# A change to a kernel

A Trainium2 kernel in Tile. Each change is traced through the code before it is run; then its result is given, and at the end why.

## The inputs

From the reference program:

~~~python
D_MODEL = 1024
BATCH = 1
SEQ = 256
DEPTH = 2
CHUNK = 64
Q_BLOCK = 128
NORM_EPS = 1e-6
RWKV_HEADS = 8
RWKV_HEAD_DIM = 64
RWKV_WIDTH = RWKV_HEADS * RWKV_HEAD_DIM
DECAY_LORA = 64
ICLR_LORA = 64
GATE_LORA = 128
DECAY_SCALE = math.exp(-0.5)
LNX_EPS = 64e-5
MLA_HEADS = 8
Q_LORA = 384
KV_LORA = 256
QK_NOPE = 64
QK_ROPE = 32
V_HEAD = 64
ROPE_THETA = 10000.0
D_FF = 2816
N_EXPERTS = 8
TOP_K = 2
D_FF_EXPERT = 3584
N_DENSE = (DEPTH + 1) // 2
N_MOE = DEPTH // 2
SHIFT_SIZES = (RWKV_WIDTH, RWKV_WIDTH, RWKV_WIDTH, DECAY_LORA, ICLR_LORA, GATE_LORA)
REST_SIZES = (Q_LORA, KV_LORA, QK_ROPE, D_MODEL, D_MODEL)
SHIFT_WIDTH = sum(SHIFT_SIZES)
IN_WIDTH = SHIFT_WIDTH + sum(REST_SIZES)
HEAD_DIM = 64
A_HEADS = 8
IDX_HEADS = 4
IDX_DIM = 64
TOPK_MAX = 256
B_HEADS = 4
B_VDIM = 2 * HEAD_DIM
D_A = A_HEADS * HEAD_DIM
D_B = B_HEADS * B_VDIM
FFN_HIDDEN = -(-8 * D_MODEL // (3 * 256)) * 256
EPS = 1e-6
DENSE_Q_BLOCK = 128
SPARSE_Q_BLOCK = 32
POS_OFFSET_MAX = 4096
def setup_inputs(seed=0):
    out = dict(first_inputs(seed))
    for name, value in second_inputs(seed + 1).items():
        if name != "x":
            out[name + "_2"] = value
    return out
def setup_inputs(seed=0):
    import zlib
    import numpy as np
    out = dict(_drawn_inputs(seed))
    spreads = {}
    factors = {'a0': 3.275,
     'k_k': 4.222,
     'lnx_g': 3.534,
     'lnx_b': 4.752,
     'q_norm': 7.506,
     'kv_norm': 3.501,
     'router_b': 3.096,
     'a_q_norm_2': 8.0,
     'a_k_norm_2': 8.0,
     'idx_k_norm_2': 3.684,
     'b_q_norm_2': 4.416,
     'b_k_norm_2': 4.991,
     'b_subln_2': 3.488}
    for name, (base, spread) in spreads.items():
        noise = np.random.default_rng([zlib.crc32(name.encode()), seed]).standard_normal(out[name].shape)
        drawn = base * np.exp(spread * noise) if base else spread * noise
        out[name] = __import__('jax').numpy.asarray(drawn.astype(out[name].dtype))
    for name, factor in factors.items():
        out[name] = (out[name] * factor).astype(out[name].dtype)
    return out
~~~

## The kernel

This version passes the check below. Parts that the changes do not touch are left out, as marked.

~~~python
import math
from collections import namedtuple
from contextlib import ExitStack, contextmanager
from functools import partial
import numpy as np
import concourse.bass as bass
import concourse.tile as tile
from concourse import mybir
from concourse._compat import with_exitstack
F32 = mybir.dt.float32
F32R = mybir.dt.float32r
BF16 = mybir.dt.bfloat16
I32 = mybir.dt.int32
AF = mybir.ActivationFunctionType
OP = mybir.AluOpType
AX = mybir.AxisListType
PSUM = bass.MemoryType.PSUM
D = 1024
T = 256
DECAY_SCALE = math.exp(-0.5)
LNX_EPS = 64e-5
BANKS = {"mix1": (2, 3, 3), "moe": (2, 4, 2)}
# ... lines 23 to 28 stand in the diff
_COLS = []
def _col_layout():
    off, n = {}, 0
    for l in range(2):
        for name, k in (("tshift_mu", 14), ("w0", 4), ("a0", 4), ("k_k", 4), ("k_a", 4), ("r_k", 4),
                        ("lnx_g", 4), ("lnx_b", 4), ("norm_mix", 8), ("norm_ffn", 8), ("q_norm", 3),
# ... lines 35 to 44 left out
class Prog:
    def __init__(self, tc, I, out, ctx, dbg=None):
        self.tc, self.nc, self.I, self.out, self.ctx = tc, tc.nc, I, out, ctx
        self.dbg = dbg or (lambda *a: None)
        p = lambda name, bufs, **k: ctx.enter_context(tc.tile_pool(name=name, bufs=bufs, **k))
        self.cp = p("const", 1)
        self.sm = p("small", 4)
        self.dram = p("dram", 2, space=bass.MemoryType.DRAM)
        self.gatep = p("gate", 2)
        self.ada_pools = ctx.enter_context(ExitStack())
        self.awp = self.ada_pools.enter_context(tc.tile_pool(name="awp", bufs=3))
        self.accp = self.ada_pools.enter_context(tc.tile_pool(name="acc", bufs=1))
# ... lines 57 to 59 left out
        self.queue = [(p, l, j) for l in range(2) for j in range(2) for p in ("norm", "gate")]
        self.done, self.upto, self.running = set(), None, None
# ... lines 62 to 65 left out
    def phase(self, **bufs):
        old = dict(self.pools)
        with ExitStack() as ctx:
            for tag, n in bufs.items():
                self.pools[tag] = ctx.enter_context(self.tc.tile_pool(name=tag, bufs=n))
            yield
        self.pools = old
    @contextmanager
    def weights(self, unit, raw, hi, lo):
        with ExitStack() as ctx:
            self.unit = unit
            self.ring = [ctx.enter_context(self.tc.tile_pool(name=n, bufs=b))
                         for n, b in (("wraw", raw), ("whi", hi), ("wlo", lo))]
            yield
    @contextmanager
    def banks(self, a=3, b=3, c=2):
        with ExitStack() as ctx:
            self.pa, self.pb, self.pc = [ctx.enter_context(self.tc.tile_pool(name=n, bufs=k, space=PSUM))
                                         for n, k in (("pa", a), ("pb", b), ("pc", c))]
            yield
    def tl(self, tag, shape, name, dt=F32):
        return self.pools[tag].tile(shape, dt, name=name, tag=tag)
    def ps(self, pool=None):
        return (pool or self.pb).tile([128, 512], F32, name="psx", tag="ps")
    def fill(self):
        if self.running is None:
            if not self.queue or self.upto is None or self.upto in self.done:
                return
            self.running = self.queue.pop(0)
            self.steps = self.modulate(*self.running)
        if next(self.steps, True):
            self.done.add(self.running)
            self.running = None
    def need(self, key):
        if not self.done and self.running is None:
            self.queue = self.queue[self.queue.index(key):]
        upto, self.upto = self.upto, key
        while key not in self.done:
            self.fill()
        self.upto = upto
    def consts(self):
        nc, cp, I = self.nc, self.cp, self.I
        self.cols = self.const("cols", nc.scalar)
        self.x = cp.tile([128, 2, D], F32, name="x")
        self.silu_c = cp.tile([128, 8], F32, name="silu_c")
        nc.scalar.activation(self.silu_c, self.col("c"), AF.Silu)
        self.ident = self.const("k_ident", nc.scalar)
# ... lines 113 to 123 left out
        self.cos = self.rows = None
# ... lines 125 to 129 left out
    def masks(self):
        nc, cp, const = self.nc, self.cp, self.const
        self.identb = cp.tile([128, 128], BF16, name="identb")
        nc.vector.tensor_copy(self.identb, self.ident)
# ... lines 134 to 138 left out
        self.id64 = const("k_id64")
        self.sel_id = self.id64[:, None, :].to_broadcast([128, 8, 64])
# ... lines 141 to 147 left out
    def ropes(self):
        nc, cp, I = self.nc, self.cp, self.I
        if self.cos is not None:
            return
        with self.phase(e1=4):
            self.angles()
    def angles(self):
        nc, cp, I = self.nc, self.cp, self.I
        freq = self.sm.tile([128, 48], F32, name="freq", bufs=1)
# ... lines 157 to 159 left out
        pi = self.sm.tile([128, 2, 2], I32, name="pi", bufs=1)
        for i, name in enumerate(("positions", "positions_2")):
            nc.scalar.dma_start(pi[:, i], I[name].rearrange("(t p) -> p t", p=128))
        pf = self.sm.tile([128, 2, 2], F32, name="pf", bufs=1)
# ... lines 164 to 169 left out
        big = 12582912.0
        nc.vector.tensor_scalar(n, ang, 1.0 / (2 * math.pi), big, op0=OP.mult, op1=OP.add)
        nc.vector.tensor_scalar(n, n, big, None, op0=OP.subtract)
# ... lines 173 to 184 left out
    def wload(self, w, k0, nk, c0, n):
        nc = self.nc
        raw, hi, lo = [p.tile([128, self.unit], dt, name="w", tag="w")[:, :nk * n]
                       for p, dt in zip(self.ring, (F32, F32R, F32R))]
        r = lambda t: t.rearrange("p (k n) -> p k n", k=nk)
        nc.sync.dma_start(r(raw), w[k0 * 128:(k0 + nk) * 128, c0:c0 + n].rearrange("(k p) n -> p k n", p=128))
        with ExitStack() as after:
            if self.behind:
                after.enter_context(self.tc.issue_after(self.behind.pop()))
            nc.scalar.activation(hi, raw, AF.Copy)
            nc.vector.tensor_sub(lo, raw, hi.bitcast(F32))
        self.due += self.rate
        while self.due >= 1:
            self.due -= 1
            self.fill()
        return r(hi), r(lo)
    def three(self, o, a, b, first, last, **k):
        mm = self.nc.tensor.matmul
        mm(o, a[0], b[0], start=first, stop=False, **k)
        mm(o, a[0], b[1], start=False, stop=False, **k)
        mm(o, a[1], b[0], start=False, stop=last, **k)
    def product(self, o, a, b, first, last):
        if len(a) == 2:
            return self.three(o, a, b, first, last)
        self.nc.tensor.matmul(o, a[0], b[0], start=first, stop=False)
        self.nc.tensor.matmul(o, a[0], b[1], start=False, stop=last)
    def gemm_m(self, *a, **k):
        for _ in self.gemm_steps(*a, **k):
            pass
    def gemm_steps(self, x, w, kt, c0, n, evac, join=1):
        xh, xl = x
        ps = [self.ps(self.pa) for t in range(2)]
        step = min(kt, self.unit // n)
        loads = [(k0, min(step, kt - k0)) for k0 in range(0, kt, step)]
        for g in [loads[i:i + 1] for i in range(len(loads) - join)] + [loads[-join:]]:
            ws = [self.wload(w, k0, nk, c0, n) for k0, nk in g]
            for t in range(2):
                ts = slice(t * 128, t * 128 + 128)
                for (k0, nk), (wh, wl) in zip(g, ws):
                    for k in range(nk):
                        kk = k0 + k
                        h, l = xh[kk // 4][:, kk % 4, ts], xl[kk // 4][:, kk % 4, ts]
                        o = ps[t][:, :n]
                        self.three(o, (h, l), (wh[:, k], wl[:, k]), kk == 0, kk == kt - 1)
# ... lines 229 to 231 left out
    def gemm_s(self, x, w, c0, evac, pool=None):
        nc = self.nc
        xh, xl = x
        ps = self.ps(pool or self.pa)
        step = self.unit // 256
        for k0 in range(0, 8, step):
            wh, wl = self.wload(w, k0, step, c0, 256)
            for c in range(2):
                o = ps[:, c * T:c * T + T]
                cs = slice(c * 128, c * 128 + 128)
                for k in range(step):
                    kk = k0 + k
                    h, l = xh[kk // 4][:, kk % 4], xl[kk // 4][:, kk % 4]
                    self.three(o, (wh[:, k, cs], wl[:, k, cs]), (h, l), kk == 0 and c == 0, kk == 7,
# ... lines 246 to 251 left out
    def split(self, hi, lo, src, scale=1.0):
        nc = self.nc
        nc.scalar.activation(hi, src, AF.Copy, scale=scale)
        if scale == 1.0:
            nc.vector.tensor_sub(lo, src, hi.bitcast(F32))
        else:
            nc.vector.scalar_tensor_tensor(lo, src, scale, hi.bitcast(F32), op0=OP.mult, op1=OP.subtract)
    def split_T(self, x, t, src, nk, k0=0, scale=1.0):
        nc = self.nc
        ts = slice(t * 128, t * 128 + 128)
        for h in range(0, nk, 4):
            m = min(4, nk - h)
            ps = self.ps()
            for k in range(m):
                nc.tensor.transpose(ps[:, k * 128:k * 128 + 128], src[:, (h + k) * 128:(h + k) * 128 + 128], self.ident)
            i = (k0 + h) // 4
            self.split(x[0][i][:, :m, ts], x[1][i][:, :m, ts],
                       ps[:, :m * 128].rearrange("p (k n) -> p k n", k=m), scale)
    def modulate(self, part, l, j):
        nc, I = self.nc, self.I
        w = I["ada_w"][l * 2 + j].rearrange("(k p) n -> p k n", p=128)
        if part == "norm":
            m = self.sm.tile([128, 24], F32, name="adac", bufs=2)
        else:
            gate = self.gatep.tile([128, D], F32, name="gate")
        both, late = "aw" in self.pools, None
        for c0 in (0, D, 512, D + 512) if part == "norm" else (2 * D, 2 * D + 512):
            a = self.pools.get("ac", self.accp).tile([128, 512], F32, name="acc")
            pr = self.ps(self.pc) if both else None
            if part == "gate" and c0 == 2 * D:
                nc.sync.dma_start(gate, I["ada_b"][l * 2 + j:l * 2 + j + 1, 2 * D:].to_broadcast([128, D]))
            nk = 2 if both else 1
            for k0 in range(0, 8, nk):
                rv = self.pools.get("aw", self.awp).tile([128, nk, 512], F32, name="aw")
                nc.sync.dma_start(rv, w[:, k0:k0 + nk, c0:c0 + 512])
# ... lines 287 to 294 left out
                if k0 == 2 and late:
                    late()
                    late = None
                if k0 in (0, 2, 4) if both else k0 in (1, 3, 5):
                    yield
            def close(c0=c0, a=a, pr=None):
                ps = self.ps(self.pa)
                if part == "norm":
                    sl = slice(c0 // 128, c0 // 128 + 4)
                    for k in range(4):
                        ks = slice(k * 128, k * 128 + 128)
# ... lines 306 to 308 left out
                    nc.vector.tensor_tensor(m[:, sl], ps[:, :4], self.col("ada_b", l, j)[:, sl], op=OP.add)
                    if c0 >= D:
                        gs = slice(sl.start - 8, sl.stop - 8)
                        norm = self.col("norm_ffn" if j else "norm_mix", l)
                        nc.vector.scalar_tensor_tensor(m[:, 16:][:, gs], m[:, sl], 1.0, norm[:, gs], op0=OP.add, op1=OP.mult)
                else:
                    hs = slice(c0 - 2 * D, c0 - 2 * D + 512)
                    nc.tensor.matmul(ps, self.ones, a, start=True, stop=True)
                    nc.vector.tensor_tensor(gate[:, hs], gate[:, hs], ps, op=OP.add)
            if both:
                ar = self.tl("ar", [1, 512], "arow")
                nc.scalar.activation(ar, pr[:1], AF.Copy)
                late = partial(close, pr=ar)
            else:
                close()
            if c0 not in (D + 512, 2 * D + 512):
                yield
        if late:
            late()
# ... lines 328 to 347 left out
    def square(self, t, n):
        j = self.sm.tile([128, 512], BF16, name="junk", bufs=1)
        ns = slice(n * 512, n * 512 + 512)
# ... lines 351 to 372 left out
    def row(self, w):
        g = self.gatep.tile([128, D], F32, name="gate")
# ... lines 375 to 377 left out
        ps = self.ps(pool)
# ... lines 379 to 382 left out
    def normed_T(self, r, h, t, pool=None):
        nc = self.nc
        x = self.x[:, t, h * 512:h * 512 + 512]
        xs = self.tl("j2", [128, 512], "xs")
# ... lines 387 to 429 left out
    def tanh_gate(self, w, c0, h, tag="tg", steps=False):
# ... lines 431 to 438 left out
    def gated(self, m, g, x, w, mx=None):
        nc = self.nc
        for n in range(2):
            ns = slice(n * 512, n * 512 + 512)
# ... lines 443 to 461 left out
    def ahead(self, g):
        x = self.pair(8, "hn", "h")
        def half(t, n):
            ns, ts = slice(n * 512, n * 512 + 512), slice(t * 128, t * 128 + 128)
            xs = self.tl("xs", [128, 512], "xg")
# ... lines 467 to 479 left out
    def mix1(self, l):
        I = self.I
        w_in = I["w_in"][l]
        with self.weights(1024, 3, 2, 2):
# ... lines 484 to 486 left out
            with self.phase(h=4, o=2, rp=7, t2=2, tg=2):
# ... lines 488 to 493 left out
                with self.phase(co=1, rk=1, el=3, e1=10, s4=2, zb=3, s2=2, m4=4, m3=4, m2=4, mk=1, m1=3):
                    o = self.pair(4, "o", "o")
                    first, rest = self.rwkv(l, w_in, h)
# ... lines 497 to 537 left out
    def rwkv(self, l, w_in, h):
        nc, I = self.nc, self.I
# ... lines 540 to 574 left out
        for c in range(4):
            cs = slice(c * 128, c * 128 + 128)
# ... lines 577 to 620 left out
    def rwkv_rest(self, l, w_in, h, AR, KB, KB2, k, wc, wag, gup):
# ... lines 622 to 624 left out
        for x, c0 in ((r, 0), (v, 1024)):
# ... lines 626 to 628 left out
        for c in range(4):
            cs = slice(c * 128, c * 128 + 128)
            nc.gpsimd.tensor_tensor(k[:, c], k[:, c], r[:, c], op=OP.mult)
            nc.gpsimd.tensor_tensor(AR[c][:, :, 1], AR[c][:, :, 1], v64(r[:, c]), op=OP.mult)
        for c in range(0, 4, 2):
            pq = self.ps(self.pc)
            for i in range(2):
                cs = slice((c + i) * 128, (c + i) * 128 + 128)
# ... lines 637 to 639 left out
    def rwkv_chain(self, l, TT, AR, KB, KB2, kr, v, gt, wc):
# ... lines 641 to 649 left out
        def gram(ch):
            G = self.tl("c4", [128, 8, 128], "gm")
            for e in range(2):
                p0 = 64 * e
                pg = self.ps(self.pc)
# ... lines 655 to 661 left out
        def values(ch):
            pt = self.ps(self.pc)
# ... lines 664 to 671 left out
        for ch in range(4):
# ... lines 673 to 681 left out
            Z = self.tl("c2", [128, 8, 64], "z")
# ... lines 683 to 687 left out
            if ch < 3:
# ... lines 689 to 694 left out
                for e in range(2):
                    es = slice(64 * e, 64 * e + 64)
# ... lines 697 to 731 left out
    def carried(self, KB2, wc, ch):
# ... lines 733 to 737 left out
        pt = self.ps(self.pc)
# ... lines 739 to 743 left out
    def group_norm(self, l, t, ys, bv, gt, y):
# ... lines 745 to 756 left out
        pt = self.ps(self.pc)
# ... lines 758 to 767 left out
    def solve(self, AR, KB):
# ... lines 769 to 771 left out
        NT = self.tl("s4", [128, 2, 8, 64], "nt")
# ... lines 773 to 807 left out
        halves = (slice(0, 64), slice(64, 128))
        Z = [self.tl("zb", [128, 8, 128], "zb") for i in range(3)]
# ... lines 810 to 819 left out
        def rest(beside):
# ... lines 821 to 831 left out
            H = []
            for i in range(2):
                inverse(Dm[:, i], i, nx[0])
                blocks(Z[2], Dm[:, i])
                p1, p2 = times(Z[i], Dm[:, i]), times(Z[2], NT[:, i])
# ... lines 837 to 841 left out
            for step in range(2):
                for i in range(2):
                    p3 = times(Z[i], H[i])
# ... lines 845 to 855 left out
    def softmax_pv(self, t, score, scale, v, vw, mask, out):
# ... lines 857 to 863 left out
        for j in range(8 // g):
# ... lines 865 to 870 left out
            sl = slice(hs[0], hs[-1] + 1, 2)
# ... lines 872 to 876 left out
            P = self.tl("m2", [128, 512], "P")
# ... lines 878 to 880 left out
            pt = self.ps()
            for i in range(4):
                nc.tensor.transpose(pt[:, i * 128:i * 128 + 128], P[:, i * 128:i * 128 + 128], self.ident)
            PT = self.tl("m2", [128, 512], "PT")
# ... lines 885 to 905 left out
        nc, I = self.nc, self.I
# ... lines 907 to 934 left out
        for c0 in range(0, 768, 256):
# ... lines 936 to 1000 left out
    def ffn(self, h, w1, c1, w3, c3, w2, evac, r=None):
        nc = self.nc
        rows = lambda a: a.rearrange("p (c s) -> p c s", c=2)
        rb = None if r is None else r[:, None, :].to_broadcast([128, 2, T])
        a = self.pair(22, "a", "a4")
        for f in range(11):
            sl = [None]
# ... lines 1008 to 1024 left out
            self.gemm_s(h, w3, c3 + f * 256, ev3)
        for n in range(2):
            self.gemm_m(a, w2, 22, n * 512, 512, lambda t, ps: evac(t, n, ps), join=JF if n else 1)
    def ffn1(self):
        I = self.I
        def evac(*a):
            self.need(("gate", 0, 1))
            self.add_gated(self.gates[0, 1])(*a)
        with self.weights(1024, 4, 4, 4):
# ... lines 1034 to 1036 left out
            with self.phase(h=4, a4=12, f2=6, mu=2):
                h = self.norm_pair(*self.ada[0, 1])
                self.ffn(h, I["ffn_w1"][0], 0, I["ffn_w3"][0], 0, I["ffn_w2"][0], evac)
    def block2(self):
        I = self.I
        if self.rows is None:
# ... lines 1043 to 1046 left out
        with self.weights(1024, 4, 4, 4), self.phase(h=4, tab=2, tn=6):
# ... lines 1048 to 1056 left out
    def open_rows(self):
        self.row_pools = self.ctx.enter_context(ExitStack())
        self.rows = self.row_pools.enter_context(self.tc.tile_pool(name="rows", bufs=2, side="right"))
    def gains(self):
        nc, I = self.nc, self.I
        self.gf, self.gg = [self.rows.tile([128, D], F32, name="gain", tag="row") for i in range(2)]
        for g, w in ((self.gf, I["norm_final"]), (self.gg, I["attn_norm_2"][0])):
            nc.scalar.dma_start(g, w[None].to_broadcast([128, D]))
        nc.gpsimd.tensor_tensor(self.gg, self.gg, self.gf, op=OP.mult)
    def enter(self):
        nc = self.nc
        r = self.sm.tile([128, 4], F32, name="rstd", bufs=2)
        s1 = self.sm.tile([128, 2], F32, name="ss1", bufs=1)
        with self.phase(xs=4):
# ... lines 1071 to 1082 left out
            nc.vector.tensor_scalar(r[:, :2], s1, 1.0 / D, 1e-6, op0=OP.mult, op1=OP.add)
            nc.vector.tensor_tensor(r[:, 2:], self.ss[:, 0], self.ss[:, 1], op=OP.add)
            nc.vector.tensor_scalar(r[:, 2:], r[:, 2:], 1.0 / D, None, op0=OP.mult)
# ... lines 1086 to 1090 left out
    def ffn2(self, l, h, r, norm):
        I, nc = self.I, self.nc
        with self.phase(a4=12, f2=6, rr=1, xs=3):
            rr = self.tl("rr", [128, T], "rr")
            ps = self.ps()
            for t in range(2):
                d = self.tl("xs", [128, 128], "rd")
                nc.vector.tensor_scalar(d, self.ident, r[:, t:t + 1], None, op0=OP.mult)
                nc.tensor.matmul(ps[:, t * 128:t * 128 + 128], self.ones, d, start=True, stop=True)
            nc.scalar.copy(rr, ps[:, :T])
            x = half = None
            if norm is not None:
                x, half = self.ahead(self.row(norm))
# ... lines 1104 to 1106 left out
        nc, I = self.nc, self.I
# ... lines 1108 to 1151 left out
    def heads_T(self, dst, src, t):
        ps = self.ps()
        for c in range(4):
            self.nc.tensor.transpose(ps[:, c * 128:c * 128 + 128], src[:, c * 128:c * 128 + 128], self.ident)
        self.copy2(dst[:, :, t * 128:t * 128 + 128], ps.rearrange("p (c n) -> p c n", c=4))
    def mix2(self, l, h, r, tab, norm):
        nc, I = self.nc, self.I
        w = I["w_in_2"][l]
        with self.phase(qk=6, y4=4, m2=6, n2=11, n1=7, sb=2, tg=4, gb=2, mg=2, mu=2, xs=2):
            bias = self.index(l, w, h, r, tab)
            def qk(c0, name, rq=None):
# ... lines 1163 to 1174 left out
                self.gemm_m(h, w, 8, c0, 512, evac)
                return dst
            def vals(c0):
                v = self.tl("qk", [128, 2, 512], "v2")
                self.gemm_m(h, w, 8, c0, 512, lambda t, ps: self.copy2(v[:, t], ps, r[:, t:t + 1]))
                return v
            def gates(n0):
                g = []
                for n in range(n0, n0 + 2):
# ... lines 1184 to 1192 left out
                    g.append(tg)
                return g
            ra, rb = [self.sm.tile([128, 2, 8], F32, name="rq", bufs=2) for i in range(2)]
# ... lines 1196 to 1199 left out
            m = [self.tl("mg", [128, D], "mg") for t in range(2)]
# ... lines 1201 to 1204 left out
            x, half = self.ahead(self.row(norm))
            self.merged(mx, I["w_out_2"][l], self.add_plain(half))
            return x, self.x_rstd(True)
    def index(self, l, w, h, r, tab):
# ... lines 1209 to 1213 left out
        for t in range(2):
# ... lines 1215 to 1222 left out
            for c in range(2):
                nc.tensor.transpose(ps[:, c * 128:c * 128 + 128], q[:, c * 2:c * 2 + 2].rearrange("p h c -> p (h c)"),
                                    self.ident)
            nc.tensor.transpose(ps[:, 256:384], k.rearrange("p h c -> p (h c)"), self.ident)
            ts = slice(t * 128, t * 128 + 128)
# ... lines 1228 to 1230 left out
        for t in range(2):
            ts = slice(t * 128, t * 128 + 128)
            nk = (t + 1) * 128
            iw = self.sm.tile([128, 4], F32, name="iw", bufs=2)
            nc.vector.tensor_scalar(iw, ix[t][:, 320:324], 0.5 * 0.125, None, op0=OP.mult)
            sc = self.tl("n1", [128, T], "sc")
            first = True
            for e in range(2):
                ps = self.ps()
                es = slice(64 * e, 64 * e + 64)
                for c in range(2):
                    nc.tensor.matmul(ps[:, c * T:c * T + nk], qT[es, c, ts], kT[es, :nk], start=True, stop=True)
                for c in range(2):
                    r = self.tl("n1", [128, T], "rl")
                    nc.scalar.activation(r[:, :nk], ps[:, c * T:c * T + nk], AF.Relu)
                    wh = iw[:, 2 * c + e:2 * c + e + 1]
                    if first:
                        nc.vector.tensor_scalar(sc[:, :nk], r[:, :nk], wh, None, op0=OP.mult)
                    else:
                        nc.vector.scalar_tensor_tensor(sc[:, :nk], r[:, :nk], wh, sc[:, :nk], op0=OP.mult, op1=OP.add)
                    first = False
# ... lines 1252 to 1259 left out
            bias.append(b)
        return bias
    def sparse(self, q, rq, k, v, bias):
        nc = self.nc
        y = self.pair(4, "ya", "y4")
        for t in range(2):
            ts = slice(t * 128, t * 128 + 128)
            def score(ps, h, nk):
                es = slice(64 * (h % 2), 64 * (h % 2) + 64)
                nc.tensor.matmul(ps, q[es, h // 2, ts], k[es, h // 2, :nk], start=True, stop=False)
# ... lines 1270 to 1280 left out
    def diff(self, l, q, rq, k, v):
        nc, I = self.nc, self.I
# ... lines 1283 to 1288 left out
        lm = self.sm.tile([128, 4], F32, name="lm", bufs=2)
# ... lines 1290 to 1297 left out
        for t in range(2):
            ts = slice(t * 128, t * 128 + 128)
            def score(ps, h, nk):
                es = slice(64 * (h % 2), 64 * (h % 2) + 64)
                nc.tensor.matmul(ps, q[es, h // 2, ts], k[es, h // 2, :nk], start=True, stop=False)
# ... lines 1303 to 1320 left out
            self.softmax_pv(t, score, rq[:, t], lambda kt, h: v[:, kt, (h // 2) * 128:(h // 2) * 128 + 128], 128, mask, out)
        return y
    def moe(self):
        nc, tc, I = self.nc, self.tc, self.I
        self.need(("norm", 1, 1))
        self.need(("gate", 1, 1))
# ... lines 1327 to 1333 stand in the diff
                t = self.tl("kc", list(a.shape), n)
                nc.scalar.dma_start(t, a)
                setattr(self, n, t)
            self.sums = self.od.tile([128, 2, 128], BF16, name="sums")
            nc.gpsimd.tensor_copy(self.sums[:, 0], self.before)
            nc.gpsimd.memset(self.sums[:, 1], 1.0)
# ... lines 1340 to 1346 stand in the diff
            of = lambda e: [w[bass.ds(e, 1)].rearrange("o k n -> (o k) n") for w in ws]
# ... lines 1348 to 1356 stand in the diff
    def more(self, h, gate, n, job, j):
        with self.tc.If(n > j, preferred_fallthrough_block=False):
            self.stream(h, [job(j)], gate)
            if j < 2:
                self.more(h, gate, n, job, j + 1)
    def order(self, comb, pos, count):
        nc = self.nc
        tile = lambda shape, name, dt=F32: self.od.tile(shape, dt, name=name)
        v, hot, m, tie = tile([128, 5, 8], "ov"), tile([128, 10, 8], "hot"), tile([128, 8, 8], "om"), tile([128, 8, 8], "ot")
        key, rank, cap, over, cum = [v[:, i] for i in range(5)]
# ... lines 1367 to 1369 left out
        kf, ke = key[:, None, :].to_broadcast(wide), key[:, :, None].to_broadcast(wide)
        nc.vector.tensor_tensor(tie, kf, ke, op=OP.is_equal)
        nc.vector.tensor_tensor(tie, tie, self.tri8, op=OP.mult)
        nc.vector.tensor_tensor(m, kf, ke, op=OP.is_lt)
        nc.vector.tensor_tensor(m, m, tie, op=OP.add)
        nc.vector.tensor_reduce(rank, m, axis=AX.X, op=OP.add)
# ... lines 1376 to 1381 stand in the diff
        for j in range(3):
            nc.vector.scalar_tensor_tensor(hot[:, 7 + j], cum, float(j + 1), over, op0=OP.is_equal, op1=OP.mult)
        p, q, r = tile([128, 10, 2, 8], "pickp"), tile([128, 2, 10, 2], "pick"), tile([128, 10, 8], "picke")
        rest = tile([128, 2, 8], "prest")
        nc.vector.tensor_tensor(rest, pos, cap[:, None, :].to_broadcast([128, 2, 8]), op=OP.subtract)
        for i, js, src in ((0, slice(0, 7), pos), (0, slice(7, 10), rest), (1, slice(0, 10), comb)):
            n = js.stop - js.start
# ... lines 1389 to 1400 stand in the diff
        nc.scalar.dma_start(rw, I["router_w"][0].rearrange("(k p) e -> p k e", p=128))
        rb = cp.tile([128, 8], F32, name="rb")
        nc.scalar.dma_start(rb, I["router_b"][0:1].to_broadcast([128, 8]))
        logits = cp.tile([128, 2, 8], F32, name="logits")
        pl = self.ps(self.pc)
        fs = []
        def use(t, k0, f):
# ... lines 1408 to 1410 left out
            fs.append((t, k0, f))
        def keep(t, k0, f):
            ps = self.ps()
            for k in range(4):
                nc.tensor.transpose(ps[:, k * 128:k * 128 + 128], f[:, k], self.ident)
            ks = slice(k0 * 128, k0 * 128 + 512)
            self.split(h[t][0][:, ks], h[t][1][:, ks], ps)
        with self.phase(j2=8):
# ... lines 1419 to 1425 left out
    def route(self, logits):
        nc, od = self.nc, self.od
        tile = lambda shape, name: od.tile(shape, F32, name=name)
        comb, pos, count = tile([128, 2, 8], "comb"), tile([128, 2, 8], "pos"), tile([128, 8], "count")
        sel = od.tile([128, 2, 8], BF16, name="sel")
# ... lines 1431 to 1440 left out
        ps = self.ps()
        before, ones = self.sums[:, 0], self.sums[:, 1]
# ... lines 1443 to 1447 left out
        nc.vector.tensor_scalar(pos, sel, -4096.0, 4096.0, op0=OP.mult, op1=OP.add)
        nc.vector.tensor_tensor(pos, ps[:, :16].rearrange("p (t e) -> p t e", t=2), pos, op=OP.add)
# ... lines 1450 to 1455 left out
        nc.vector.tensor_reduce(v[:, :2], q[:, :, :2].rearrange("p t i e -> p i t e"), axis=AX.X, op=OP.add)
        nc.vector.tensor_tensor(v[:, 2], v[:, 1], v[:, 0], op=OP.subtract)
        nc.scalar.activation(v[:, 2], v[:, 2], AF.Exp)
        nc.vector.tensor_scalar(v[:, 3], v[:, 2], 1.0, None, op0=OP.add)
        nc.vector.reciprocal(v[:, 0], v[:, 3])
        nc.vector.tensor_tensor(v[:, 1], v[:, 2], v[:, 0], op=OP.mult)
# ... lines 1462 to 1480 stand in the diff
                ks = range(k4, k4 + 512 // n)
                ps = self.ps().rearrange("p (k n) -> p k n", n=n)
                for k in ks:
                    for t in range(2):
                        nc.tensor.matmul(ps[:, k - k4], h[t][i][:, k * 128:k * 128 + 128], P[t][:, :n], start=t == 0,
                                         stop=t == 1)
                self.copy2(x[0][:, :, i * 64:i * 64 + 64] if small else x[i][:, k4:k4 + 4], ps)
        ps = self.ps(self.pc)
        for t in range(2):
            nc.tensor.matmul(ps[:, 256:257], P[t].bitcast(F32), comb[:, t:t + 1], start=t == 0, stop=t == 1)
# ... lines 1491 to 1562 stand in the diff
            for g in range(2 * len(a)):
                k0 = c0 // 128 + g * 2
                wh, wl = self.wload(jobs[j].w2, k0, 2, 0, D)
                for i, ns in halves:
                    for k in range(2):
# ... lines 1568 to 1605 stand in the diff
    cols = np.zeros((128, NCOLS), f)
    for key, (n, k) in COLS.items():
        if key == "c":
            v = a["c"][0]
        elif key[0] == "ada_b":
            v = a["ada_b"][key[1], key[2], :2 * D]
# ... lines 1612 to 1614 left out
    o = {"cols": cols, "x": a["x"][0], "positions": a["positions"][0], "positions_2": a["positions_2"][0],
         "ada_w": a["ada_w"].reshape(4, D, 3 * D), "ada_b": a["ada_b"].reshape(4, 3 * D)}
# ... lines 1617 to 1650 left out
def kernel(**inputs):
# ... lines 1652 to 1655 left out
    arrays, I = {}, {}
# ... lines 1657 to 1659 left out
        I[name] = nc.dram_tensor(f"in_{name}_dram", a.shape, mybir.dt.from_np(a.dtype), kind="ExternalInput").ap()
    out = nc.dram_tensor("out_0_dram", (T, D), F32, kind="ExternalOutput").ap()
# ... lines 1662 to 1664 left out
    return r.results[0]["out_0_dram"].reshape(1, T, D)
~~~

## The check

Each version is built for the chip and then run in the instruction-level simulator with its race detector on. The run must end, and the outputs must be finite and agree with the reference within bounds. A version can fail by a data race, a semaphore race, a deadlock, NaN or inf, wrong values, a read of memory that it has not written, or a refusal by the build. The simulator fills memory that was never written with NaN and refuses most reads of bytes that still belong to an earlier tile. Tile gives a tile its slot at its first write; tiles of one tag take their slots in the order in which the code first writes them, while other ready work may be reordered; a deadlock over slots is found when the kernel is built.

## Change 1, to the kernel above

~~~diff
--- before.py
+++ after.py
@@ -23,6 +23,7 @@
 NEG = -float(2 ** 100)
 JM, JF = 2, 2
 RATES = 0.4, 0.65, 0.8
+BESIDE = ((1,), (0, 3), (), (0, 3), (), (0, 2), ())
 Job = namedtuple("Job", "pos comb w1 w3 w2 small")
 MARK = -3.0e38
 FILL = -1.0e30
@@ -1327,7 +1328,7 @@
         self.ada_pools.close()
         self.open_rows()
         g, s = self.ada[1, 1]
-        with self.weights(2048, 6, 4, 3), self.phase(t4=4, kc=3), tc.tile_pool(name="od", bufs=1) as self.od:
+        with self.weights(2048, 5, 4, 3), self.phase(t4=4, kc=3), tc.tile_pool(name="od", bufs=1) as self.od:
             h = [[self.tl("t4", [128, D], "ht", F32R) for i in range(2)] for t in range(2)]
             for i, n in enumerate(("iota", "before", "tri8")):
                 a = I["k_" + n]
@@ -1340,7 +1341,7 @@
             self.experts(h, self.gates[1, 1], *self.route_h(g, s, h))
     def experts(self, h, gate, comb, pos, count):
         nc, tc, I = self.nc, self.tc, self.I
-        with self.phase(xe=4, eu=2, ea=6, ey=4, oh=8):
+        with self.phase(xe=3, bx=3, eu=2, ea=7, ey=4, oh=6, bt=4):
             ws = [I[k][0] for k in ("moe_w1", "moe_w3", "moe_w2")]
             first = self.gather(h, pos[:, :, 0], comb[:, :, 0])
             pick = self.order(comb, pos, count)
@@ -1348,9 +1349,11 @@
             es = [nc.sync.value_load(pick["num"][0:1, j:j + 1], min_val=1, max_val=7) for j in range(7)]
             job = lambda j, e, small=False: Job(pick["pos"][:, j], pick["comb"][:, j], *of(e), small)
             jobs = [Job(pos[:, :, 0], comb[:, :, 0], *(w[0] for w in ws), False)]
-            jobs += [job(j, es[j], j < 3) for j in (0, 3, 1, 4, 2, 5, 6)]
+            jobs += [job(j, es[j], j < 3) for j in (0, 3, 1, 4, 2, 5)]
+            full = [self.gather(h, pick["pos"][:, 6], pick["comb"][:, 6], tags=("bx", "ey", "bt")),
+                    self.gather(h, pick["next"], pick["comb"][:, 6], True, ("bx", "ey", "bt"))]
+            self.stream(h, jobs, gate, (full, *of(es[6])), BESIDE, first)
             self.gains()
-            self.stream(h, jobs, gate, first)
             n = nc.values_load(pick["num"][0:1, 10:11], min_val=0, max_val=3)
             self.more(h, gate, n, lambda j: job(7 + j, nc.sync.value_load(pick["num"][0:1, 7 + j:8 + j], min_val=0,
                                                                           max_val=7)), 0)
@@ -1376,6 +1379,7 @@
         nc.vector.tensor_tensor(hot[:, :7], rank[:, None, :].to_broadcast([128, 7, 8]),
                                 self.iota[:, :7, None].to_broadcast([128, 7, 8]), op=OP.is_equal)
         nc.vector.tensor_scalar(cap, rank, 2.5, 64.0, op0=OP.is_gt, op1=OP.mult)
+        nc.vector.scalar_tensor_tensor(cap, hot[:, 6], 64.0, cap, op0=OP.mult, op1=OP.add)
         nc.vector.tensor_scalar(cap, cap, 64.0, None, op0=OP.add)
         nc.vector.tensor_tensor(over, count, cap, op=OP.is_gt)
         nc.vector.tensor_tensor_scan(cum, self.ones[:, :8], over, 0.0, OP.mult, OP.add)
@@ -1389,12 +1393,14 @@
             nc.vector.tensor_tensor(p[:, js], src[:, None].to_broadcast([128, n, 2, 8]),
                                     hot[:, js, None, :].to_broadcast([128, n, 2, 8]), op=OP.mult)
             nc.vector.tensor_reduce(q[:, i, js], p[:, js], axis=AX.X, op=OP.add)
+        after = tile([128, 2], "after")
+        nc.vector.tensor_scalar(after, q[:, 0, 6], -128.0, None, op0=OP.add)
         e, num = tile([128, 11], "ef"), tile([128, 11], "num", I32)
         nc.vector.tensor_tensor(r, hot, self.iota[:, None, :8].to_broadcast([128, 10, 8]), op=OP.mult)
         nc.vector.tensor_reduce(e[:, :10], r, axis=AX.X, op=OP.add)
         nc.vector.tensor_copy(e[:, 10:], cum[:, 7:])
         nc.vector.tensor_copy(num, e)
-        return {"num": num, "pos": q[:, 0], "comb": q[:, 1]}
+        return {"num": num, "pos": q[:, 0], "comb": q[:, 1], "next": after}
     def route_h(self, g, s, h):
         nc, I, cp = self.nc, self.I, self.od
         rw = cp.tile([128, 8, 8], F32, name="rw")
@@ -1462,19 +1468,19 @@
         nc.vector.tensor_tensor(s, s, v[:, :2, :, None].to_broadcast([128, 2, 2, 8]), op=OP.mult)
         nc.vector.tensor_tensor(comb, s[:, 0], s[:, 1], op=OP.add)
         return comb, pos, count
-    def onehot(self, pos, small):
+    def onehot(self, pos, small, tag):
         P = []
         for t in range(2):
-            p = self.tl("oh", [128, 128], "oneh", F32R)
+            p = self.tl(tag, [128, 512 if tag == "ey" else 128], "oneh", F32R)[:, :128]
             i = self.iota[:, None, :64].to_broadcast([128, 2, 64]) if small else self.iota
             o = p.rearrange("p (h n) -> p h n", h=2) if small else p
             self.nc.vector.tensor_scalar(o, i, pos[:, t:t + 1], None, op0=OP.is_equal)
             P.append(p)
         return P
-    def gather(self, h, pos, comb, small=False):
-        nc = self.nc
-        P = self.onehot(pos, small)
-        x = [self.tl("xe", [128, 8, 128], "xe", F32R) for i in range(1 if small else 2)]
+    def gather(self, h, pos, comb, small=False, tags=("xe", "oh", "oh")):
+        nc = self.nc
+        P = self.onehot(pos, small, tags[1])
+        x = [self.tl(tags[0], [128, 8, 128], "xe", F32R) for i in range(1 if small else 2)]
         n = 64 if small else 128
         for i in range(2):
             for k4 in range(0, 8, 512 // n):
@@ -1491,72 +1497,81 @@
         cs = self.sm.tile([128, 1], F32, name="cs")
         nc.vector.tensor_copy(cs, ps[:, 256:257])
         ps = self.ps(self.pc)
-        PT = [self.tl("oh", [128, 128], "pt", F32R) for t in range(2)]
+        PT = [self.tl(tags[2], [128, 128], "pt", F32R) for t in range(2)]
         for t in range(2):
             nc.tensor.transpose(ps[:, t * 128:t * 128 + 128], P[t].bitcast(F32), self.ident)
             nc.scalar.activation(PT[t], ps[:, t * 128:t * 128 + 128], AF.Copy)
         return x, PT, cs
-    def hidden(self, x, w1, w3, c0, n, small=False):
-        nc = self.nc
-        cuts = [slice(i, i + 512) for i in range(0, n, 512)]
+    def hidden(self, xs, w1, w3, c0, n):
+        nc = self.nc
+        cuts = [(x, slice(i, i + 512)) for x in xs for i in range(0, n, 512)]
         pg = []
         for w in (w1, w3):
             pg.append([self.ps() for c in cuts])
             step = 2048 // n
             for k0 in range(0, 8, step):
                 wh, wl = self.wload(w, k0, step, c0, n)
-                for sl, ps in zip(cuts, pg[-1]):
+                for (x, sl), ps in zip(cuts, pg[-1]):
                     for k in range(step):
                         kk = k0 + k
-                        self.product(ps, x(kk), (wh[:, k, sl], wl[:, k, sl]), kk == 0, kk == 7)
-        if small:
-            return self.hidden_T(pg)
-        us = []
-        for p1, p3 in zip(*pg):
-            u = self.tl("eu", [128, 512], "eu")
-            nc.scalar.activation(u, p1, AF.Silu)
-            nc.vector.tensor_tensor(u, u, p3, op=OP.mult)
-            us.append(u)
+                        self.product(ps, [p[:, kk] for p in x], (wh[:, k, sl], wl[:, k, sl]), kk == 0, kk == 7)
+        made = [(self.hidden_T if len(x) == 1 else self.hidden_P)(p1, p3) for (x, sl), p1, p3 in zip(cuts, *pg)]
+        return lambda: [m() for m in made]
+    def hidden_P(self, p1, p3):
+        nc = self.nc
+        u = self.tl("eu", [128, 512], "eu")
+        nc.scalar.activation(u, p1, AF.Silu)
+        nc.vector.tensor_tensor(u, u, p3, op=OP.mult)
         def transposed():
-            out = []
-            for u in us:
-                ps = self.ps(self.pc)
+            ps = self.ps(self.pc)
+            for k in range(4):
+                nc.tensor.transpose(ps[:, k * 128:k * 128 + 128], u[:, k * 128:k * 128 + 128], self.ident)
+            a = [self.tl("ea", [128, 4, 128], "ea", F32R) for i in range(2)]
+            self.split(a[0], a[1], ps.rearrange("p (k n) -> p k n", k=4))
+            return a
+        return transposed
+    def hidden_T(self, p1, p3):
+        nc = self.nc
+        us = [self.tl("ea", [128, 512], "eh") for i in range(2)]
+        for u, p in zip(us, (p1, p3)):
+            nc.scalar.copy(u, p)
+        def transposed():
+            ps = self.ps(self.pc).rearrange("p (i k n) -> p i k n", i=2, k=4)
+            for i in range(2):
                 for k in range(4):
-                    nc.tensor.transpose(ps[:, k * 128:k * 128 + 128], u[:, k * 128:k * 128 + 128], self.ident)
-                a = [self.tl("ea", [128, 4, 128], "ea", F32R) for i in range(2)]
-                self.split(a[0], a[1], ps.rearrange("p (k n) -> p k n", k=4))
-                out.append(a)
-            return out
+                    nc.tensor.matmul(ps[:, i, k], us[i][:, k * 128:k * 128 + 128], self.id64, start=True, stop=True)
+            v = self.tl("eu", [128, 4, 64], "ev")
+            nc.scalar.activation(v, ps[:, 0], AF.Silu)
+            nc.vector.tensor_tensor(v, v, ps[:, 1], op=OP.mult)
+            a = self.tl("ea", [128, 4, 128], "ea", F32R)
+            self.split(a[:, :, :64], a[:, :, 64:], v)
+            return [a]
         return transposed
-    def hidden_T(self, pg):
-        nc = self.nc
-        us = []
-        for ps in zip(*pg):
-            us.append([self.tl("ea", [128, 512], "eh") for p in ps])
-            for u, p in zip(us[-1], ps):
-                nc.scalar.copy(u, p)
-        def transposed():
-            out = []
-            for u in us:
-                ps = self.ps(self.pc).rearrange("p (i k n) -> p i k n", i=2, k=4)
-                for i in range(2):
-                    for k in range(4):
-                        nc.tensor.matmul(ps[:, i, k], u[i][:, k * 128:k * 128 + 128], self.id64, start=True, stop=True)
-                v = self.tl("eu", [128, 4, 64], "ev")
-                nc.scalar.activation(v, ps[:, 0], AF.Silu)
-                nc.vector.tensor_tensor(v, v, ps[:, 1], op=OP.mult)
-                a = self.tl("ea", [128, 4, 128], "ea", F32R)
-                self.split(a[:, :, :64], a[:, :, 64:], v)
-                out.append([a])
-            return out
-        return transposed
-    def stream(self, h, jobs, gate, got=None):
+    def stream(self, h, jobs, gate, big=None, beside=(), got=None):
         nc = self.nc
         fetch = lambda j: self.gather(h, j.pos, j.comb, j.small)
         got = {0: got or fetch(jobs[0])}
-        y, parts, end = {}, {}, len(jobs) - 1
+        y, late, done, end = {}, None, 0, len(jobs) - 1
+        if big:
+            acc = [self.rows.tile([128, D], F32, name="acc", tag="row") for t in range(2)]
         groups = [(i * 1024, min(1024, 3584 - i * 1024)) for i in range(4)]
         halves = [(i, slice(i * 512, i * 512 + 512)) for i in range(2)]
+        def weighted(outs, cs):
+            parts = []
+            for (i, ns), o in zip(halves, outs):
+                p = [self.tl("ey", [128, 512], "ey", F32R) for _ in range(2)]
+                nc.vector.scalar_tensor_tensor(o, o, cs, gate[:, ns], op0=OP.mult, op1=OP.mult)
+                self.split(p[0], p[1], o)
+                parts.append(p)
+            return parts
+        def scatter(back, parts):
+            for (i, ns), p in zip(halves, parts):
+                for t in range(2):
+                    ps = self.ps(self.pc)
+                    nc.tensor.matmul(ps, back[t], p[0], start=True, stop=False)
+                    nc.tensor.matmul(ps, back[t], p[1], start=False, stop=True)
+                    o = self.x[:, t, ns]
+                    nc.vector.tensor_tensor(o, o, ps, op=OP.add)
         def second(j, c0, a):
             if c0 == 0:
                 y[j] = [self.ps(self.pa) for i in range(2)]
@@ -1568,38 +1583,40 @@
                         x = [p[:, g % 2 * 2 + k] for p in a[g // 2]]
                         self.product(y[j][i], x, (wh[:, k, ns], wl[:, k, ns]), k0 + k == 0, k0 + k == 27)
             if k0 == 26:
-                parts[j] = []
+                y[j] = weighted(y[j], got[j][2])
+        def second_big(c0, a):
+            w = [self.wload(big[3], c0 // 128 + g * 2, 2, 0, D) for g in range(2)]
+            for t in range(2):
                 for i, ns in halves:
-                    p = [self.tl("ey", [128, 512], "ey", F32R) for _ in range(2)]
-                    u = self.tl("eu", [128, 512], "yu")
-                    nc.vector.scalar_tensor_tensor(u, y[j][i], got[j][2], gate[:, ns], op0=OP.mult, op1=OP.mult)
-                    self.split(p[0], p[1], u)
-                    parts[j].append(p)
-                del y[j]
-        def scatter(j):
-            for i, ns in halves:
-                p = parts[j][i]
-                for t in range(2):
                     ps = self.ps(self.pc)
-                    nc.tensor.matmul(ps, got[j][1][t], p[0], start=True, stop=False)
-                    nc.tensor.matmul(ps, got[j][1][t], p[1], start=False, stop=True)
-                    o = self.x[:, t, ns]
-                    nc.vector.tensor_tensor(o, o, ps, op=OP.add)
-            del got[j], parts[j]
-        rows = lambda x: lambda k: [p[:, k] for p in x]
-        late = None
+                    for k in range(4):
+                        wh, wl = w[k // 2]
+                        self.product(ps, [p[:, k] for p in a[t]], (wh[:, k % 2, ns], wl[:, k % 2, ns]), k == 0, k == 3)
+                    o = acc[t][:, ns]
+                    if c0:
+                        nc.vector.tensor_tensor(o, o, ps, op=OP.add)
+                    else:
+                        nc.vector.tensor_copy(o, ps)
+            if c0 == 3072:
+                for o, (x, back, cs) in zip(acc, big[0]):
+                    scatter(back, weighted([o[:, ns] for i, ns in halves], cs))
         for j, job in enumerate(jobs):
             for g, (c0, n) in enumerate(groups):
-                made = self.hidden(rows(got[j][0]), job.w1, job.w3, c0, n, job.small)
+                made = self.hidden([got[j][0]], job.w1, job.w3, c0, n)
                 if late:
                     late()
                 if g == 1 and j:
-                    scatter(j - 1)
+                    scatter(got.pop(j - 1)[1], y.pop(j - 1))
                 late = partial(second, j, c0, made())
+                if big and g in beside[j]:
+                    made = self.hidden([b[0] for b in big[0]], big[1], big[2], done * 512, 512)
+                    late()
+                    late = partial(second_big, done * 512, made())
+                    done += 1
                 if g == 2 and j < end:
                     got[j + 1] = fetch(jobs[j + 1])
         late()
-        scatter(end)
+        scatter(got[end][1], y[end])
 def host(inputs):
     a = {k: np.asarray(v) for k, v in inputs.items()}
     f = np.float32
~~~

### Trace

1. Hunks in order.
 - `BESIDE`: new constant, seven tuples.
 - `moe`: raw ring 6 to 5.
 - `experts`: `xe` 4→3, new `bx=3`, `ea` 6→7, `oh` 8→6, new `bt=4`. Job 6 leaves the list, two gathers fill `full`, and `gains` moves behind `stream`.
 - `order`: `cap` of rank 6 grows by 64; new tile `after`, returned as `"next"`.
 - `onehot` and `gather`: tags become arguments; one-hots may sit in `ey`.
 - `hidden`: takes several `xs`; split into `hidden_P` and `hidden_T`.
 - `stream`: `acc` in tag `row`, `weighted` in place, `scatter(back, parts)`, `second_big`.

2. Does the schedule cover expert 6? `jobs` has 1 + 6 = 7 entries and `BESIDE` has 7. The hits are 1+2+0+2+0+2+0 = 7, so `done * 512` runs 0, 512, ..., 3072, and 7 × 512 = 3584. `c0 == 3072` is met once, from `late` of j=5, g=2, and executed at j=5, g=3. Calls from `more` pass `big=None`, so `if big and g in beside[j]` never indexes the empty tuple.

3. Are the token ranges consistent? For rank 6, `cap` = 64 (`is_gt 2.5`), +64 from `hot[:, 6]`, +64 = 192. The first gather takes positions 0..127, and the second uses `q[:, 0, 6] - 128` with `small=True`, which matches 0..63, so 128..191. Overflow uses `rest = pos - cap`, starting at 192, and at most 256-192 = 64 remain. Unselected tokens carry 4096 and match nothing; those below 128 go negative and match nothing. `hot[:, :7]` is written before `hot[:, 6]` is read. `q[:, 0, :7]` is complete before `after` reads it, since that line follows the loop. No token is lost or doubled.

4. Arguments: `(full, *of(es[6]))` gives big[1]=w1, big[2]=w3, big[3]=w2, and `hidden(..., big[1], big[2], ...)` and `wload(big[3], ...)` agree. For n=512, step is 4 and 4 × 512 = 2048 = `unit`. In `second_big`, 2 × 1024 = 2048 and blocks `c0//128 + 0..3` cover 512 hidden columns. The two loads hold 2 hi of 4 and 2 lo of 3.

5. `hidden` on the pair: `cuts` = [(two tiles, 0:512), (one tile, 0:512)], four `pb` banks for w1 and w3, and `BANKS["moe"]` gives `pb` 4. Full jobs at n=1024 also take four. `hidden_P`/`hidden_T` empty the banks at once. `zip(cuts, *pg)` yields (x, sl), p1, p3. The small operand has length 1, so `product` issues two matmuls, with hi rows in partitions 0..63 and lo rows in 64..127. `hidden_T` adds the halves through `id64` before Silu. In `second_big` the halves stay apart in `acc[1]`; the duplicated one-hot in `PT` sums them in the scatter. The step between is linear, so the values hold.

6. Could `ea` run out at 7? Full job, n=1024: 4 held by `late`.
 - j=0, g=1: 4 tiles from `made()`, then 2 `eh` of the pair: 6. `late()` frees 4; then 2+1 more are made as `eh` frees.
 - j=1, g=0: small job, 4 `eh` plus 2 held from job 0's last group: 6. After `late()`, 2 made. Pair: 2 `eh` + 2 = 4, then 3 held.
 - j=1, g=1: 3 held + 4 `eh` = 7. Exactly full; `late()` then frees 3 before `made()` asks.
 - j=5, g=3: 3 held + 2 `eh` = 5.
The peak is 7, which closes it.

7. `eu`=2: full job 2, freed by `made()`; then the pair's one `u`, freed by its transposes before `ev`. `weighted` no longer takes an `eu`, so the demand during `late()` falls.

8. `ey`=4: four one-hots before the stream, each done after its transposes. `weighted` takes 4. At the end of expert 6, are job parts still held? y[4] is scattered at j=5, g=1; the big scatter runs at g=3; y[5] is weighted at j=6, g=0. Within the big one, four tiles are made and scattered, then four more. This fits. Columns 128:512 of a one-hot slot are unwritten, but `[:, :128]` bounds every read.

9. `xe`=3: current and next alternate 2 and 1 tiles: 3. `bx` 2+1 = 3. `bt` 2+2 = 4. `oh`: current PT 2, new P 2, new PT 2 = 6, with the previous PT popped at g=1 before the fetch at g=2.

10. `cs` sits in `sm` with 4 slots and is untouched by the diff, while two now live through to j=5. Live: full0, full1, current, next. fetch(jobs[2]) at j=1, g=2 is the fifth; `cs` of job 0 is last read by `weighted` at j=1, g=0. fetch(jobs[3]) at j=2, g=2: job 1's was read at j=1, g=3. Each later fetch also finds one free. The oldest slot stays held by full0, which would block a strict rotation, but slots are taken from a free pool, so four suffice with none spare.

11. `y` and `got`: y[j] holds `pa` banks until k0 == 26, then becomes the parts list. y[j+1] is opened by `second(j+1, 0)`, always later. `got.pop(j-1)[1]` comes after `weighted` has read `got[j-1][2]`. The end uses `got[end]`, `y[end]`, also for a single job.

12. Operands of `weighted`: o in PSUM, fp32, read and rewritten by VectorE, with `gate` in SBUF. The Trainium skill's page on PSUM allows one PSUM tensor input and 4-byte writes; pointer scalars do not count. The split then has one PSUM source. For `acc` everything is SBUF. `second_big` adds one PSUM source to `acc`. Its first chunk takes the `tensor_copy` branch, since c0=0, so both halves of both `acc` tiles are written before any add.

13. `row`, 2 slots: `acc` twice, then `gains` twice. `gains` is traced after the last read of `acc`, so its DMAs wait for the release; nothing printed in `stream` or `more` reads `gf` or `gg`.

14. Space per partition: raw −8192, `xe`+`bx` +8192, `ea` +2048, `oh` −1024, `bt` +2048, `after` about +32: net about 3.0 KiB. Known parts: rings 98304, t4 16384, kc about 1536, the experts phase 56320, rows 8192, gates 8192, x 8192: 197120 of about 212992. The remaining constants, `small` and `od` stand partly in omitted lines, so the total cannot be formed; about 15.5 KiB is left for them. A residual risk.

15. Weighing: no ordering, shape or value fault was found. The riskiest accesses are the seventh `ea` tile at j=1, g=1, closed by `late()` before `made()`, and the long-lived `cs` pair, closed by `weighted(y[j], got[j][2])` ahead of each fetch. The unformed space total and exact slot fits leave some doubt. The forecast is a pass.

Verdict before the run: it passes the check (chance of passing: 79 in 100).

### Result

The version passed the check. It also gave the right result on a Trainium2 chip.

## Why change 1 passed

A near version deadlocked:

~~~text
DeadlockException: Deadlock detected!
Tile gate_21537 (needed by I-21538, InstDMACopy from kernel.py::376) is waiting for a slot of tag 'gate' (without tag= or offset=, a tile's tag is its name) of pool 'gate' (bufs=2); all of that tag's slots are held by gate_21257, gate_6395.
Tile gain_16420 (needed by I-16422, InstDMACopy from kernel.py::1065) is waiting for a slot of tag 'row' of pool 'rows' (bufs=2); all of that tag's slots are held by acc_8805, acc_8806.
Tile yu_15620 (needed by I-15621, InstTensorScalarPtr from kernel.py::1564) is waiting for a slot of tag 'eu' of pool 'eu' (bufs=2); all of that tag's slots are held by eu_15552, eu_15555.
[cut]
~~~

From that version to this one (the hunks that bear on the fault; 5 others are left out):

~~~diff
--- before.py
+++ after.py
@@ -24,5 +24,5 @@
 JM, JF = 2, 2
 RATES = 0.4, 0.65, 0.8
-BESIDE = ((1,), (0, 3), (), (0, 3), (), (0, 3), ())
+BESIDE = ((1,), (0, 3), (), (0, 3), (), (0, 2), ())
 Job = namedtuple("Job", "pos comb w1 w3 w2 small")
 MARK = -3.0e38
@@ -1561,7 +1561,6 @@
             for (i, ns), o in zip(halves, outs):
                 p = [self.tl("ey", [128, 512], "ey", F32R) for _ in range(2)]
-                u = self.tl("eu", [128, 512], "yu")
-                nc.vector.scalar_tensor_tensor(u, o, cs, gate[:, ns], op0=OP.mult, op1=OP.mult)
-                self.split(p[0], p[1], u)
+                nc.vector.scalar_tensor_tensor(o, o, cs, gate[:, ns], op0=OP.mult, op1=OP.mult)
+                self.split(p[0], p[1], o)
                 parts.append(p)
             return parts
~~~

The riskiest place is the finish of expert 6 inside `late()`. There `second_big` runs `weighted` and then `scatter`, before the transposes in `made()`. The code and Tile's slot order decide it: `pc` tiles are first written in code order, so those transposes must come after the big scatter's.

In the near version `BESIDE` had `(0, 3)` at j=5. That put the last `second_big` at j=6, g=0, where full job 6 had just put two `u` tiles in `eu` (2 slots). `weighted` then asked for a third, `yu`. The two `u` are freed by transposes into `pc`, queued behind a scatter that needs `yu`, which closes a cycle. The message shows `yu_15620` waiting on `eu_15552` and `eu_15555`; that this is j=6, g=0 is likely, as it names no trip.

Two lines prevent it. `nc.vector.scalar_tensor_tensor(o, o, cs, ...)` takes no `eu`. `(0, 2)` runs the finish at j=5, g=3 beside a small job, whose `hidden_T` takes `eu` only in `made()`.

The schedule also protects `ey`: with `(0, 3)`, job 5's four parts would fill it until j=6, g=1, so in-place scaling alone would likely still deadlock (not run). The old kernel's `yu` survived because its scatter came at g=1, after the transposes.

The trace in hindsight. The forecast was right. Step 8 did most: it placed the big scatter at j=5, g=3, between y[4]'s scatter and y[5]'s weighting. Step 7 saw that `weighted` takes no `eu`, but did not trace the cycle through `pc` order that makes this matter. Recounts agree: seven hits, an `ea` peak of 7 (also at j=3 and j=5, g=1), and 197120 bytes with 15872 left. The result settles the open space total of step 14, which rested on left-out lines, and the exact fits of `ea`, `oh` and `cs`. Step 10 leaned on slots coming from a free pool.

To carry over. When Tile work that allocates, computes and scatters is deferred between a producer and the transposes that free its tiles, follow every shared tag, PSUM included, in first-write order at each trip where the deferred work can land. Check whether the freeing instruction's own output tile queues behind the waiting work.
